# Start-up of the block: input loads, first weight splits, first-norm scaling, and the division of the adaptive-modulation sums between the PE and Vector engines

A Trainium2 kernel in raw Bass, reviewed for correctness before it was run.

## The reference

~~~python
import jax, jax.numpy as jnp
from jax import lax
import numpy as np
D_MODEL = 1024
BATCH = 1
SEQ = 1024
DEPTH = 1
CHUNK = 64
RET_HEADS = 8
RET_DQK = 64
RET_DV = 128
SB_HEADS = 8
SB_DH = 64
SB_BLOCK = 128
D_FF = 4 * D_MODEL
ROPE_BASE = 10000.0
EPS = 1e-6
RET_QK = RET_HEADS * RET_DQK
RET_V = RET_HEADS * RET_DV
SB_W = SB_HEADS * SB_DH
IN_SPLITS = (RET_QK, RET_QK, RET_V, RET_V, SB_W, SB_W, SB_W, D_MODEL, D_MODEL)
D_IN = 2 * RET_QK + 2 * RET_V + 3 * SB_W + 2 * D_MODEL
kernel_name = "hybrid_retention_stickbreaking_block"
def rmsnorm(x, g):
    xf = x.astype(jnp.float32)
    y = xf * lax.rsqrt(jnp.mean(xf * xf, axis=-1, keepdims=True) + EPS)
    return y * g
def modulate(h, shift, scale):
    return h * (1.0 + scale[:, None, :]) + shift[:, None, :]
def rotary(x, pos):
    d = x.shape[-1]
    inv_freq = ROPE_BASE ** (-jnp.arange(0, d, 2, dtype=jnp.float32) / d)
    ang = pos.astype(jnp.float32)[..., None] * inv_freq
    cos = jnp.cos(ang)[:, :, None, :]
    sin = jnp.sin(ang)[:, :, None, :]
    x1, x2 = x[..., : d // 2], x[..., d // 2:]
    return jnp.concatenate([x1 * cos - x2 * sin, x1 * sin + x2 * cos], axis=-1)
def retention(q, k, v, pos):
    B, S = q.shape[0], q.shape[1]
    nc = S // CHUNK
    q = rotary(q.astype(jnp.float32), pos)
    k = rotary(k.astype(jnp.float32), pos) * (RET_DQK ** -0.5)
    v = v.astype(jnp.float32)
    log_gamma = jnp.log1p(-(2.0 ** (-5.0 - jnp.arange(RET_HEADS, dtype=jnp.float32))))
    qc = q.reshape(B, nc, CHUNK, RET_HEADS, RET_DQK)
    kc = k.reshape(B, nc, CHUNK, RET_HEADS, RET_DQK)
    vc = v.reshape(B, nc, CHUNK, RET_HEADS, RET_DV)
    idx = jnp.arange(CHUNK, dtype=jnp.float32)
    intra_decay = jnp.exp(jnp.abs(idx[:, None] - idx[None, :])[None] * log_gamma[:, None, None])
    scores = jnp.einsum('bnihd,bnjhd->bnhij', qc, kc) * intra_decay
    intra = jnp.einsum('bnhij,bnjhe->bnihe', scores, vc)
    k_to_end = jnp.exp((CHUNK - 1.0 - idx)[:, None] * log_gamma[None, :])
    kv = jnp.einsum('bnjhd,jh,bnjhe->nbhde', kc, k_to_end, vc)
    chunk_decay = jnp.exp(CHUNK * log_gamma)[None, :, None, None]
    def step(state, kv_n):
        return state * chunk_decay + kv_n, state
    _, s_prev = lax.scan(step, jnp.zeros(kv.shape[1:], jnp.float32), kv)
    q_from_start = jnp.exp((idx + 1.0)[:, None] * log_gamma[None, :])
    cross = jnp.einsum('bnihd,ih,nbhde->bnihe', qc, q_from_start, s_prev)
    return (intra + cross).reshape(B, S, RET_HEADS, RET_DV)
def stick_breaking(q, k, v):
    S = q.shape[1]
    scale = SB_DH ** -0.5
    q = q.astype(jnp.float32)
    k = k.astype(jnp.float32)
    v = v.astype(jnp.float32)
    outs = []
    for blk in range(S // SB_BLOCK):
        t0 = blk * SB_BLOCK
        t1 = t0 + SB_BLOCK
        z = jnp.einsum('bthd,bshd->bhts', q[:, t0:t1], k[:, :t1]) * scale
        t_idx = t0 + jnp.arange(SB_BLOCK)
        s_idx = jnp.arange(t1)
        valid = s_idx[None, :] < t_idx[:, None]
        log_1m = jnp.where(valid, -jax.nn.softplus(z), 0.0)
        log_stick = lax.cumsum(log_1m, axis=3, reverse=True) - log_1m
        a = jnp.where(valid, jnp.exp(jax.nn.log_sigmoid(z) + log_stick), 0.0)
        outs.append(jnp.einsum('bhts,bshd->bthd', a, v[:, :t1]))
    return jnp.concatenate(outs, axis=1)
def setup_inputs(seed: int = 0) -> dict:
    key = jax.random.key(seed)
    ks = jax.random.split(key, 18)
    nrm = jax.random.normal
    f32 = jnp.float32
    x = nrm(ks[0], (BATCH, SEQ, D_MODEL), f32)
    c = nrm(ks[1], (BATCH, D_MODEL), f32)
    offset = jax.random.randint(ks[2], (BATCH, 1), 0, 256, dtype=jnp.int32) * CHUNK
    positions = (offset + jnp.arange(SEQ, dtype=jnp.int32)[None, :]).astype(jnp.int32)
    ada_w = nrm(ks[3], (DEPTH, D_MODEL, 6 * D_MODEL), f32) * D_MODEL ** -0.5
    ada_b = 0.01 * nrm(ks[4], (DEPTH, 6 * D_MODEL), f32)
    pre_mix_g = 1.0 + 0.02 * nrm(ks[5], (DEPTH, D_MODEL), f32)
    post_mix_g = 1.0 + 0.02 * nrm(ks[6], (DEPTH, D_MODEL), f32)
    pre_ffn_g = 1.0 + 0.02 * nrm(ks[7], (DEPTH, D_MODEL), f32)
    post_ffn_g = 1.0 + 0.02 * nrm(ks[8], (DEPTH, D_MODEL), f32)
    w_in = nrm(ks[9], (DEPTH, D_MODEL, D_IN), f32) * D_MODEL ** -0.5
    ret_gn_g = 1.0 + 0.02 * nrm(ks[10], (DEPTH, RET_V), f32)
    w_ret_branch = nrm(ks[11], (DEPTH, RET_V, D_MODEL), f32) * RET_V ** -0.5
    w_sb_branch = nrm(ks[12], (DEPTH, SB_W, D_MODEL), f32) * SB_W ** -0.5
    w_out = nrm(ks[13], (DEPTH, D_MODEL, D_MODEL), f32) * D_MODEL ** -0.5
    w_ff1 = nrm(ks[14], (DEPTH, D_MODEL, D_FF), f32) * D_MODEL ** -0.5
    w_ff2 = nrm(ks[15], (DEPTH, D_FF, D_MODEL), f32) * D_FF ** -0.5
    return {"x": x, "c": c, "positions": positions, "ada_w": ada_w, "ada_b": ada_b,
            "pre_mix_g": pre_mix_g, "post_mix_g": post_mix_g, "pre_ffn_g": pre_ffn_g,
            "post_ffn_g": post_ffn_g, "w_in": w_in, "ret_gn_g": ret_gn_g,
            "w_ret_branch": w_ret_branch, "w_sb_branch": w_sb_branch, "w_out": w_out,
            "w_ff1": w_ff1, "w_ff2": w_ff2}
def reference(x, c, positions, ada_w, ada_b, pre_mix_g, post_mix_g, pre_ffn_g, post_ffn_g,
              w_in, ret_gn_g, w_ret_branch, w_sb_branch, w_out, w_ff1, w_ff2):
    out_dtype = x.dtype
    B, S, _ = x.shape
    split_pts = [int(p) for p in np.cumsum(IN_SPLITS)[:-1]]
    h_res = x.astype(jnp.float32)
    for l in range(DEPTH):
        mod = jax.nn.silu(c.astype(jnp.float32)) @ ada_w[l] + ada_b[l]
        sh1, sc1, gt1, sh2, sc2, gt2 = jnp.split(mod, 6, axis=-1)
        h = modulate(rmsnorm(h_res, pre_mix_g[l]), sh1, sc1)
        proj = h @ w_in[l]
        q_r, k_r, v_r, g_r, q_s, k_s, v_s, a_r, a_s = jnp.split(proj, split_pts, axis=-1)
        ret = retention(q_r.reshape(B, S, RET_HEADS, RET_DQK),
                        k_r.reshape(B, S, RET_HEADS, RET_DQK),
                        v_r.reshape(B, S, RET_HEADS, RET_DV), positions)
        mu = jnp.mean(ret, axis=-1, keepdims=True)
        var = jnp.mean(jnp.square(ret - mu), axis=-1, keepdims=True)
        ret = (ret - mu) * lax.rsqrt(var + EPS) * ret_gn_g[l].reshape(RET_HEADS, RET_DV)
        ret = jax.nn.silu(g_r) * ret.reshape(B, S, RET_V)
        sb = stick_breaking(q_s.reshape(B, S, SB_HEADS, SB_DH),
                            k_s.reshape(B, S, SB_HEADS, SB_DH),
                            v_s.reshape(B, S, SB_HEADS, SB_DH)).reshape(B, S, SB_W)
        mixed = (jax.nn.sigmoid(a_r) * (ret @ w_ret_branch[l])
                 + jax.nn.sigmoid(a_s) * (sb @ w_sb_branch[l]))
        y = mixed @ w_out[l]
        h_res = h_res + gt1[:, None, :] * rmsnorm(y, post_mix_g[l])
        h2 = modulate(rmsnorm(h_res, pre_ffn_g[l]), sh2, sc2)
        f = jnp.square(jax.nn.relu(h2 @ w_ff1[l])) @ w_ff2[l]
        h_res = h_res + gt2[:, None, :] * rmsnorm(f, post_ffn_g[l])
    return h_res.astype(out_dtype)
_drawn_inputs = setup_inputs
def setup_inputs(seed=0):
    import zlib
    import numpy as np
    out = dict(_drawn_inputs(seed))
    spreads = {}
    factors = {'ada_b': 3.199,
     'pre_mix_g': 3.441,
     'post_mix_g': 4.805,
     'pre_ffn_g': 53.121,
     'post_ffn_g': 81.11,
     'ret_gn_g': 60.729}
    for name, (base, spread) in spreads.items():
        noise = np.random.default_rng([zlib.crc32(name.encode()), seed]).standard_normal(out[name].shape)
        drawn = base * np.exp(spread * noise) if base else spread * noise
        out[name] = __import__('jax').numpy.asarray(drawn.astype(out[name].dtype))
    for name, factor in factors.items():
        out[name] = (out[name] * factor).astype(out[name].dtype)
    return out
~~~

## The kernel before

This version passed the check below.

Parts that the change does not touch are left out, as marked.

~~~python
import math
from contextlib import ExitStack
import numpy as np
import concourse.bass as bass
from concourse import mybir
P = 128
D = 1024
S = 1024
T = S // P
KC = D // P
HALF = 512
CHUNK = 64
RET_HEADS, RET_DK, RET_DV = 8, 64, 128
SB_DH = 64
EPS = 1e-6
IN_SPLITS = (512, 512, 1024, 1024, 512, 512, 512, D, D)
PIECE = 2048
RAW = PIECE // 2
STICK_G, STICK_TILES = 2, 16
GATE_G, GATE_TILES = 2, 16
RET_G, RET_TILES = 4, 20
MERGE_G, MERGE_TILES = 4, 8
OUT_G, OUT_TILES = 8, 4
FF_G, FF_TILES = 8, 36
FF_UNITS, FF_PRODS, FF_EVS = 11, 7, 32
PC_STICK = 0
PC_GATE = PC_STICK + 3 * STICK_G
PC_RET = PC_GATE + 3 * GATE_G
PC_MERGE = PC_RET + 3 * RET_G
PC_OUT = PC_MERGE + 2 * MERGE_G
PC_FF = PC_OUT + OUT_G
PIECES = PC_FF + 4 * FF_G
TL_STICK = 1
TL_GATE = TL_STICK + STICK_G * STICK_TILES
TL_RET = TL_GATE + GATE_G * GATE_TILES
TL_MERGE = TL_RET + RET_G * RET_TILES
TL_OUT = TL_MERGE + MERGE_G * MERGE_TILES
TL_FF = TL_OUT + OUT_G * OUT_TILES
EA_STICK = 0
EA_GATE = EA_STICK + 16 * STICK_G
EA_RET = EA_GATE + 8 * GATE_G
EA_MERGE = EA_RET + 8 * RET_G
EA_OUT = EA_MERGE + 4 * MERGE_G
EA_FF = EA_OUT + OUT_TILES * OUT_G
EV_GATE = 0
EV_RET = EV_GATE + 8 * GATE_G
EV_MERGE = EV_RET + 12 * RET_G
ADA_V = 8
RAW_STICK = 0
RAW_STICK_IT = 6
RAW_GATE = RAW_STICK + STICK_G * RAW_STICK_IT
RAW_RET = RAW_GATE + 6 * GATE_G
RAW_MERGE = RAW_RET + 6 * RET_G
RAW_OUT = RAW_MERGE + 4 * MERGE_G
RAW_FF = RAW_OUT + 2 * OUT_G
C_C, C_PREMIX, C_PREFFN, C_ADAB, C_GN = 0, 8, 16, 24, 72
C_KDEC, C_ROW2, C_ROW, C_CHUNK, C_FREQ, C_END = 80, 88, 96, 104, 108, 140
MIX = [(c, slice(0, S)) for c in range(6)] + [(c, slice(th * HALF, (th + 1) * HALF)) for th in range(2) for c in (6, 7)]
UNITS = tuple(u for i in range(T) for u in ([(i, 0, i + 1, True)] if i < 4 else [(i, i - 3, i + 1, True), (i, 0, i - 3, False)]))
N_UNITS = len(UNITS)
ALL_UNITS = 4 * N_UNITS
FIRST_UNIT = tuple(k for k, u in enumerate(UNITS) if u[3])
LAST_UNIT = tuple(k for k, u in enumerate(UNITS) if u[1] == 0)
STICK_TILE = ([("q", 0, 0), ("k", 0, 0)] +
# ... lines 65 to 68 left out
TILE_AT = {t: n for n, t in enumerate(STICK_TILE)}
SLOT_FREE = {TILE_AT["k", 0, 1]: 2, TILE_AT["v", 0, 7]: 3, TILE_AT["k", 1, 1]: 4, TILE_AT["k", 2, 1]: 5, TILE_AT["v", 1, 7]: 6, TILE_AT["k", 3, 1]: 7}
LOW_AFTER = tuple(sum(t[0] in "qk" for t in STICK_TILE[:n]) for n in range(len(STICK_TILE) + 1))
STICK_BESIDE = {
    0: ((2, 0, 8), (3, 0, 8)), 1: ((4, 0, 8), (5, 0, 8)), 2: ((6, 0, 8),), 3: ((7, 0, 8), (8, 0, 8)), 4: ((9, 0, 8),),
    5: ((10, 0, 4),), 6: ((10, 4, 8),), 7: ((11, 0, 8),), 8: ((12, 0, 4),), 9: ((12, 4, 8),), 10: ((13, 0, 8),),
    12: ((14, 0, 5),), 13: ((14, 5, 8), (15, 0, 3)), 14: ((15, 3, 8),), 15: ((16, 0, 4),), 16: ((16, 4, 8),), 17: ((17, 0, 4),),
    18: ((17, 4, 8),), 19: ((18, 0, 8),), 20: ((19, 0, 8),), 21: ((20, 0, 8),), 22: ((21, 0, 8),),
    24: ((22, 0, 5),), 25: ((22, 5, 8), (23, 0, 3)), 26: ((23, 3, 8),), 27: ((24, 0, 8),), 28: ((25, 0, 8),), 29: ((26, 0, 4),),
    30: ((26, 4, 8),), 31: ((27, 0, 8),), 32: ((28, 0, 4),), 33: ((28, 4, 8),), 34: ((29, 0, 8),),
    36: ((30, 0, 5),), 37: ((30, 5, 8), (31, 0, 3)), 38: ((31, 3, 8),), 39: ((32, 0, 4),), 40: ((32, 4, 8),), 41: ((33, 0, 4),),
    42: ((33, 4, 8),), 43: ((34, 0, 4),), 44: ((34, 4, 8),), 45: ((35, 0, 4),), 46: ((35, 4, 8),)}
CHUNKS_AFTER = {1: (8, 9, 10), 2: (11, 12, 13), 3: (14, 15)}
ADA_PE = (2, 5, 8, 11, 14, 15)
ADA_RING = 3
ADA_ORDER = (1, 0, 2, 4, 3, 5)
TT = ((0, 0), (1, 0), (0, 1), (1, 1))
P1, P4, P6, P5, P7, P3, P2 = range(7)
P_FSLOT = (0, 1, 2, 0, 1, 2, 0)
P_WSLOT = (0, 1, 2, 3, 0, 1, 2)
H_ORDER = ((0, 0), (0, 1), (1, 0), (1, 1), (2, 0), (2, 1), (3, 1), (3, 0))
H_TOKENS = tuple((c, th) for th in range(2) for c in range(4))
C_FREE = (28 - FF_TILES, 32 - FF_TILES, 0, 24 - FF_TILES)
W_FREE = (2, 4, 6, 8, 12, 16, 20)
W_FREE_TOKENS = (5, 6, 7, 8, 12, 16, 20)
F_FREE = (0, 28 - FF_TILES, 32 - FF_TILES, 12, 16, 20, 24)
# ... lines 95 to 107 left out
def build_block(nc, x, wstream, ada, ada_rows, smalls, pos, ident, maskd, dprime, adab, postg, out, m1_dram, mods, x2_dram):
    f32, f32r, bf16, i32 = mybir.dt.float32, mybir.dt.float32r, mybir.dt.bfloat16, mybir.dt.int32
    ALU, ACT = mybir.AluOpType, mybir.ActivationFunctionType
    ds = bass.ds
    ctx = ExitStack()
    with ctx:
        def sem(name):
            return ctx.enter_context(nc.semaphore(name))
        def sb(name, shape, dt, c=ctx):
            return c.enter_context(nc.sbuf_tensor(name, shape, dt))
# ... lines 118 to 209 left out
        ps = ctx.enter_context(nc.psum_tensor("ps", [P, 8, HALF], f32))
# ... lines 211 to 215 left out
        def chunk_bank(u):
            return ps[:, 2 + u % 6 if u < 8 else 4 + (u - 8) % 3, :]
        def x_slot(i):
            return xs[:, (i + 4) % T, :]
        def ada_bank(v, hv):
            return px[0:1, (0, 2, 0, 0)[v] + hv, :]
        def qk_bank(t):
            return ps[:, (6, 7, 0, 1, 2, 3, 6, 7)[t], 0:256]
        def tile_bank(n):
            return ps[:, n, :] if n < 2 else ps[:, 3, :] if n % 2 == 0 else ps[:, 7, :]
        def z_bank(x, w):
            return ps[:, x % 3, 0:w]
        smalls_in, x_rows_in, c_ready = sem("smalls_in"), [sem(f"x_rows_in{n}") for n in range(6)], sem("c_ready")
        raw_full = [sem("raw_full0"), sem("raw_full1")]
        zero_set = sem("zero_set")
        w_split, stick_whi, out_whi = sem("w_split"), sem("stick_whi"), sem("out_whi")
        gemm_done = sem("gemm_done")
        ev_act, ev_dve = sem("ev_act"), sem("ev_dve")
        ada_sum, n1_sc = sem("ada_sum"), sem("n1_sc")
        ada_acc, ada_row_in = sem("ada_acc"), [sem(f"ada_row_in{n}") for n in range(ADA_RING)]
        ada_mm, ada_ev, mods_out = sem("ada_mm"), sem("ada_ev"), sem("mods_out")
        act_own, dve_own = sem("act_own"), sem("dve_own")
# ... lines 238 to 262 left out
        def _(sp):
            def load(src, slot, after):
                if after is not None:
                    sp.wait_ge(*after)
                sp.dma_start(raw[:, slot, :], src).then_inc(raw_full[slot], 16)
            xv = x.rearrange("(t p) d -> p t d", p=P)
            def x_load(n, lo, hi):
                sp.dma_start(xs[:, (lo + 4) % T:(hi + 3) % T + 1, :], xv[:, lo:hi, :]).then_inc(x_rows_in[n], 16)
            def ada_load(n, lo, hi):
                sp.dma_start(ada_s[:, lo:hi, :], ada[lo:hi, :, :].rearrange("k p n -> p k n")).then_inc(ada_in[n], 16)
            load(wstream[0, :, :], 0, None)
            load(wstream[1, :, :], 1, None)
            x_load(0, 0, 2)
            x_load(1, 2, 4)
            for n in range(ADA_V - 1):
                ada_load(n, 2 * n, 2 * n + 2)
            for n in range(ADA_V - 1, ADA_V + 1):
                ada_load(n, n + 7, n + 8)
            def piece_in(n):
                for h in range(2):
                    load(wstream[2 * n + h, :, :], h, (w_split, 4 * n + 2 * h - 2))
            def ada_rows_in(lo, hi):
                for m in range(lo, hi):
                    if m >= ADA_RING:
                        sp.wait_ge(ada_acc, m - ADA_RING + 1)
                    sp.dma_start(ada_r[:, m % ADA_RING, :], ada_rows[m, :, :]).then_inc(ada_row_in[m % ADA_RING], 16)
            piece_in(1)
            for n in range(2, 6):
# ... lines 291 to 308 left out
            def ff_second(g, b, after):
                sp.wait_ge(*after)
                sp.dma_start(w2[:, b, :], unit(g, 4 + b)).then_inc(w2_in[b], 16)
            for c in range(2):
                load(unit(0, c), c, (w_split, 4 * PC_FF - 2 + 2 * c))
            for c in range(2, 4):
                load(unit(0, c), c - 2, (ff_wlo, c - 1))
            sp.wait_ge(gemm_done, TL_FF)
            sp.dma_start(xb[:, 3, :], x.rearrange("(t p) d -> p t d", p=P)[:, 7, :]).then_inc(x_in[2], 16)
            for b in range(4):
                ff_second(0, b, (gemm_done, TL_FF))
# ... lines 320 to 328 left out
            for t in range(T):
                sp.wait_ge(fin_ready, t + 1)
                sp.dma_start(ov[:, t, :], y[:, t, :]).then_inc(out_done, 16)
            sp.wait_ge(out_done, 16 * T)
        @block.gpsimd
        def _(pool):
            def piece(n, use, slot, free):
                if free is not None:
                    pool.wait_ge(gemm_done, free)
                for h in range(2):
                    part = slice(h * RAW, (h + 1) * RAW)
                    pool.wait_ge(raw_full[h], 16 * use)
                    nc.gpsimd.tensor_tensor(w_hi[:, slot, part], raw[:, h, :], zero[:, 0:1].broadcast_to([P, RAW]), ALU.add).then_inc(w_split, 1)
                    pool.wait_ge(w_split, 4 * n + 2 * h + 1)
                    nc.gpsimd.tensor_tensor(w_lo[:, slot, part], raw[:, h, :], w_hi[:, slot, part].bitcast(f32),
                                            ALU.subtract).then_inc(w_split, 1)
            nc.gpsimd.memset(zero[:, :], 0.0).then_inc(zero_set, 1)
            pool.wait_ge(zero_set, 1)
            piece(0, 1, 0, TL_STICK)
            piece(1, 2, 1, TL_STICK)
            for n in range(2, PC_GATE + 2):
                for h in range(2):
                    part = slice(h * RAW, (h + 1) * RAW)
                    pool.wait_ge(stick_whi, 2 * (n - 2) + h + 1)
                    nc.gpsimd.tensor_tensor(w_lo[:, n % 2, part], raw[:, h, :], w_hi[:, n % 2, part].bitcast(f32),
                                            ALU.subtract).then_inc(w_split, 2)
            for j, free in ((2, 4), (3, 8), (4, 16), (5, 20)):
                piece(PC_GATE + j, RAW_GATE // 2 + j + 1, j % 2, TL_GATE + free)
            with pool.Fori(0, RET_G // 2) as g:
                for j, slot, free in ((0, 0, -4), (1, 1, 0), (2, 0, 8), (3, 1, 16), (4, 0, 20), (5, 1, 28)):
                    piece(PC_RET + 6 * g + j, RAW_RET // 2 + 6 * g + j + 1, slot,
                          TL_RET + 2 * RET_TILES * g + free)
            with pool.Fori(0, MERGE_G) as g:
# ... lines 362 to 366 left out
            for j in range(5, OUT_G):
                for h in range(2):
                    part = slice(h * RAW, (h + 1) * RAW)
                    pool.wait_ge(out_whi, 2 * (j - 5) + h + 1)
                    nc.gpsimd.tensor_tensor(w_lo[:, j % 2, part], raw[:, h, :], w_hi[:, j % 2, part].bitcast(f32),
                                            ALU.subtract).then_inc(w_split, 2)
            def add(out_, in0, in1, op):
                return nc.gpsimd.tensor_tensor(out_, in0, in1, op)
            def low(g, u, slot, src):
                pool.wait_ge(ff_whi, FF_UNITS * g + u + 1)
                add(w_lo4[:, slot, :], src, w_hi4[:, slot, :].bitcast(f32), ALU.subtract).then_inc(ff_wlo, 1)
            def ff_group(g):
                first = isinstance(g, int)
                low(g, 4 + P1, 0, b11)
                pool.wait_ge(w2_in[1], 16 * g + 16)
                pool.wait_ge(ff_wlo, FF_UNITS * g + 4 + P1 + 1)
                add(b11, b12, b11, ALU.subtract).then_inc(ff_t, 1)
                if first:
                    pool.wait_ge(x2_root, T)
                pool.wait_ge(w2_in[3], 16 * g + 16)
                pool.wait_ge(ff_t, 4 * g + 1)
                add(t2, b22, b11, ALU.subtract).then_inc(ff_t, 1)
                if not first:
                    pool.wait_ge(ff_lo, FF_PRODS * g)
                pool.wait_ge(w2_in[2], 16 * g + 16)
                pool.wait_ge(ff_t, 4 * g + 2)
                add(t4, t2, b21, ALU.subtract).then_inc(ff_t, 1)
                add(b12, b22, b12, ALU.subtract).then_inc(ff_t, 1)
# ... lines 395 to 400 left out
                for c in range(2):
                    low(g, FF_UNITS + c, c, raw[:, c, :])
                pool.wait_ge(ff_wlo, FF_UNITS * g + FF_UNITS + 2)
            for c in range(4):
                low(0, c, c, raw[:, c % 2, :])
# ... lines 406 to 417 left out
        def _(pe):
# ... lines 419 to 441 left out
                    if free(t) is not None:
                        pe.wait_ge(*free(t))
                    tile(bank(t),
                         lambda k: (xh[:, k, t * P:(t + 1) * P], xl[:, k, t * P:(t + 1) * P]),
                         lambda k: tuple(w[:, slot, k * cols:(k + 1) * cols] for w in (w_hi, w_lo)),
                         chunks, ready=ready if t == tiles[0] else None)
                    if after:
                        after(t)
            pe.sem_inc(gemm_done, 1)
            pe.wait_ge(smalls_in, 64)
            pe.wait_ge(dve_own, 1)
            def x_transposed(u):
                th, c = divmod(u, KC)
                if u in (0, 8):
                    pe.wait_ge(n1_x, 4 * (th + 1))
                if u in (6, 7):
                    pe.wait_ge(n1_split, 2 * (u - 5))
                if u >= 11:
                    pe.wait_ge(n1_split, 2 * (u - 2))
# ... lines 461 to 463 left out
                last.then_inc(n1_tr, 1)
            def ada_columns(v, rows_, vector, start, stop):
                for c in range(KC):
                    last = nc.tensor.matmul(ps[:, 0, v * KC + c:v * KC + c + 1], rows_[:, c * P:(c + 1) * P], vector,
                                            start=(start and c == 0), stop=stop, skip_group_check=True)
                return last
            def ada_slice(n):
                v, k = divmod(n, ADA_V)
                if n == 2:
                    pe.wait_ge(c_ready, 2)
                pe.wait_ge(ada_in[n // 2 if n < 15 else 8], 16)
                return ada_columns(v, ada_s[:, n, :], silu_c[:, k:k + 1], n == 2, n == 15)
            def ada_summed(v):
                pe.wait_ge(ada_sum, 6 if v == 0 else 10)
                return ada_columns(v, sg[:, v, :, :].rearrange("p h n -> p (h n)"), ones[:, 0:1], False, v == 0)
            ada_slice(2)
            for u in range(6):
                x_transposed(u)
            ada_slice(5)
            ada_summed(0)
            ada_slice(8)
            ada_slice(11)
            ada_slice(14)
            ada_summed(1)
            ada_slice(15).then_inc(ada_mm, 1)
            def passes(outp, hi, lo, r_hi_, r_lo_, start, stop):
                nc.tensor.matmul(outp, hi, r_hi_, start=start, stop=False)
                nc.tensor.matmul(outp, hi, r_lo_, start=False, stop=False)
                return nc.tensor.matmul(outp, lo, r_hi_, start=False, stop=stop)
            def scores(U):
                G, k = divmod(U, N_UNITS)
                i, b0, b1, diagonal = UNITS[k]
                w = (b1 - b0) * P
                if k in (0, 4):
# ... lines 498 to 508 left out
                if diagonal:
                    for h in range(2):
                        nc.tensor.matmul(z_bank(2 * U + h, w)[:, w - P:w], id_b[:, :], msk_b[:, :], start=False, stop=True).then_inc(z_done, 1)
            def weights_transposed(U):
                _, b0, b1, _ = UNITS[U % N_UNITS]
# ... lines 514 to 520 left out
            def times_v(U):
# ... lines 522 to 524 left out
                I = T * G + i
# ... lines 526 to 538 left out
            def stick_tile(n, k0=0, k1=KC):
# ... lines 540 to 542 left out
                if k0 == 0:
                    pe.wait_ge(w_split, 4 * piece + 4)
                    if n >= 4:
                        pe.wait_ge(*((ev_act, EA_STICK + n - 1) if STICK_TILE[n - 2][0] in "va" else (qk_low, LOW_AFTER[n - 1])))
# ... lines 547 to 556 left out
            def gate_tile(j):
                m, th = TT[j]
                pe.wait_ge(w_split, 4 * (PC_GATE + 1) + 4)
                if j < 3:
                    pe.wait_ge(sg_done, 4 * ALL_UNITS - 4 + 2 * j)
# ... lines 562 to 588 left out
            def ada_row(v):
# ... lines 590 to 592 left out
                for hv in range(2):
                    last = nc.tensor.matmul(ada_bank(v, hv), ones[:, 0:1], acc[:, v, hv, :], start=True, stop=True)
                last.then_inc(ada_mm, 1)
            for g in range(GATE_G):
                ea, ev = EA_GATE + 8 * g, EV_GATE + 8 * g
# ... lines 598 to 610 left out
            def ret_group(g, sub, it):
# ... lines 612 to 648 left out
                for i in range(T):
                    if i < T - 1:
                        pe.wait_ge(kdec_done, 8 * g + i + 1)
                        if i:
                            pe.wait_ge(state_done, 7 * g + i)
                        nc.tensor.matmul(kv_bank, qk[:, i, P:2 * P], vr[:, i, :], start=True, stop=True).then_inc(kv_done, 1)
                    g_steps(3 * i, 3 * i + 1)
                    pe.wait_ge(st_ready, 8 * g + i + 1)
# ... lines 657 to 782 left out
                        last = nc.tensor.matmul(bank, fl, wh, start=False, stop=(k == 3))
                    last.then_inc(gemm_done, 1)
            ff_group(0)
            with pe.Fori(1, FF_G - 1) as g:
                ff_group(g)
            ff_last(FF_G - 1)
        @block.scalar
        def _(act):
            own = Steps(act, act_own)
            act.dma_start(sm[:, :], smalls[:, :]).then_inc(smalls_in, 16)
            act.dma_start(pos_i[:, :], pos[:, :]).then_inc(smalls_in, 16)
            act.dma_start(id_f[:, :], ident[:, :]).then_inc(smalls_in, 16)
            act.dma_start(msk_f[:, :], maskd[:, :]).then_inc(smalls_in, 16)
            act.wait_ge(smalls_in, 64)
            nc.scalar.activation(silu_c[:, :], sm[:, C_C:C_C + KC], ACT.Sigmoid).then_inc(c_ready, 1)
            act.wait_ge(dve_own, 1)
            def square_x(i):
                if i in (0, 2) or i >= 4:
                    act.wait_ge(x_rows_in[i // 2 if i < 4 else i - 2], 16)
                own(nc.scalar.activation(sq[:, :], x_slot(i), ACT.Square, scale=D ** -0.5, accum_out=tiny[:, i:i + 1]))
            def root_x(th):
                nc.scalar.activation(tiny[:, 16 + 4 * th:20 + 4 * th], tiny[:, 4 * th:4 * th + 4], ACT.Sqrt,
                                     bias=tiny[:, 91:92]).then_inc(n1_root, 1)
            def scale_x(u):
                c = u % KC
                act.wait_ge(n1_tr, u + 1)
                nc.scalar.activation(chunk_bank(u), chunk_bank(u), ACT.Identity, bias=shift1[:, c:c + 1],
                                     scale=scale1[:, c:c + 1]).then_inc(n1_sc, 1)
            for i in range(4):
                square_x(i)
            root_x(0)
            act.wait_ge(ang_ready, 2)
            nc.scalar.activation(sinT[:, :, :], ang[:, :, :], ACT.Sin).then_inc(trig_done, 1)
            nc.scalar.activation(cosT[:, :, :], angk[:, :, :], ACT.Sin, bias=tiny[:, 90:91], scale=-1.0).then_inc(trig_done, 1)
            act.wait_ge(ada_ev, 2)
            for u in range(KC):
                scale_x(u)
                if 2 <= u < 6:
                    square_x(u + 2)
            root_x(1)
            def high(n):
                kind, at, tok = STICK_TILE[n]
                bank = tile_bank(n)
                act.wait_ge(gemm_done, TL_STICK + n + 1)
                if kind == "v":
                    nc.scalar.activation(vs[:, at, tok, :, :].rearrange("p a d -> p (a d)"), bank[:, 0:256], ACT.Copy).then_inc(ev_act, 1)
                elif kind == "a":
                    m, th = TT[tok]
                    nc.scalar.activation(m1s[:, m, th * HALF:(th + 1) * HALF], bank, ACT.Sigmoid).then_inc(ev_act, 1)
                else:
                    nc.scalar.activation(qk_hi[at % 2][:, "qk".index(kind), tok * HALF:(tok + 1) * HALF], bank, ACT.Copy,
                                         scale=SB_DH ** -0.5 if kind == "q" else 1.0).then_inc(ev_act, 1)
            def piece_high(n, h):
                act.wait_ge(raw_full[h], 16 * (n + 1))
                nc.scalar.activation(w_hi[:, n % 2, h * RAW:(h + 1) * RAW], raw[:, h, :], ACT.Copy).then_inc(stick_whi, 1)
            late = None
            high(0)
            high(1)
            for u in CHUNKS_AFTER[1]:
                scale_x(u)
            for U in range(ALL_UNITS + 3):
                if U >= 3 and (U - 3) % N_UNITS in LAST_UNIT:
                    G, k = divmod(U - 3, N_UNITS)
                    i = UNITS[k][0]
                    act.wait_ge(av_done, T * G + i + 1)
                    nc.scalar.activation(sbt_f[:, G, i * P:(i + 1) * P], px[:, 2, 0:P], ACT.Copy).then_inc(sbt_ready, 1)
                if 2 <= U < ALL_UNITS + 2:
                    _, b0, b1, _ = UNITS[(U - 2) % N_UNITS]
                    w = (b1 - b0) * P
                    act.wait_ge(at_tr, U - 1)
                    nc.scalar.activation(aT[:, :, 0:w], px[:, 0:2, 0:w], ACT.Copy).then_inc(at_ready, 1)
                if U < ALL_UNITS:
                    _, b0, b1, _ = UNITS[U % N_UNITS]
                    w = (b1 - b0) * P
                    for h in range(2):
                        z = z_bank(2 * U + h, w)
                        act.wait_ge(z_done, 2 * U + h + 1)
                        nc.scalar.activation(uu[:, U % 2, h, HALF - w:HALF], z, ACT.Sigmoid, scale=-1.0).then_inc(sg_done, 1)
                        nc.scalar.activation(sg[:, U % 2, h, 0:w], z, ACT.Sigmoid).then_inc(sg_done, 1)
                if late is not None:
                    piece_high(late, 1)
# ... lines 864 to 872 left out
            def row_out(v):
                act.wait_ge(ada_mm, 1 + v + 1)
                for hv in range(2):
                    nc.scalar.activation(acc[0:1, v, hv, :], ada_bank(v, hv), ACT.Copy).then_inc(ada_ev, 1)
                act.wait_ge(ada_ev, 2 + 2 * v + 2)
                act.dma_start(mods[v:v + 1, :], acc[0:1, v, :, :].rearrange("p a n -> p (a n)")).then_inc(mods_out, 16)
# ... lines 879 to 895 left out
            def ret_group(g, sub):
                act.dma_start(dp[:, sub, :, :], dprime[ds(g, 1), :, :, :].rearrange("a p h n -> (a p) h n")).then_inc(dp_in[sub], 16)
                tl = TL_RET + RET_TILES * g
                for i in range(T):
                    act.wait_ge(gemm_done, tl + 8 + i + 1)
                    nc.scalar.activation(vr[:, i, :], pg[:, i % 4, 0:256], ACT.Copy).then_inc(ev_act, 1)
                    act.wait_ge(qk_tr, 8 * g + i + 1)
                    nc.scalar.activation(qkT[:, i, :], px[:, i % 2, 0:256], ACT.Copy).then_inc(qkT_ready, 1)
                for i in range(T):
                    act.wait_ge(o_done, 8 * g + i + 1)
                    nc.scalar.activation(qk[:, i, :].rearrange("p (h n) -> p h n", h=2),
                                         o_banks, ACT.Copy).then_inc(o_copied, 1)
                act.wait_ge(rvar_ready, 2 * g + 2)
                nc.scalar.activation(tiny[:, 48:64], tiny[:, 32:48], ACT.Sqrt).then_inc(rroot_done, 1)
                for j in range(4):
                    act.wait_ge(gemm_done, tl + 16 + j + 1)
# ... lines 912 to 914 left out
                for u in range(4):
                    th, h = divmod(u, 2)
                    act.wait_ge(r_gated, 4 * g + u + 1)
                    nc.scalar.activation(r_hi[:, ds(2 * g + h, 1), th * HALF:(th + 1) * HALF].rearrange("p a n -> p (a n)"),
                                         wide[:, u % 2, :], ACT.Copy).then_inc(r_hi_done, 1)
            with act.Fori(0, RET_G // 2) as it:
                for sub in range(2):
# ... lines 922 to 930 left out
            for u, (c, cols) in enumerate(MIX):
                act.wait_ge(gl_mm, 2 + (12 if u < 6 else 14 if u < 8 else 16))
                nc.scalar.activation(a_hi[:, c, cols], m1[:, c, cols], ACT.Copy).then_inc(mix_hi, 1)
            act.wait_ge(gemm_done, TL_OUT)
            xv = x.rearrange("(t p) d -> p t d", p=P)
# ... lines 936 to 941 left out
            def root_mean_square(src, mean, root, sem, squares=scratch):
                own(nc.scalar.activation(squares, src, ACT.Square, scale=D ** -0.5, accum_out=mean))
                nc.scalar.activation(root, mean, ACT.Sqrt, bias=tiny[:, 91:92]).then_inc(sem, 1)
            def square_y(t):
                act.wait_ge(ev_act, EA_OUT + (16 if t < 4 else 29 + t - 4))
# ... lines 947 to 951 left out
            def scale_h2(u):
                c = u % KC
                act.wait_ge(n2_tr, u + 1)
                nc.scalar.activation(px[:, u % 4, :], px[:, u % 4, :], ACT.Identity, bias=shift2[:, c:c + 1],
                                     scale=scale2[:, c:c + 1]).then_inc(n2_sc, 1)
            def out_high(j, h):
                act.wait_ge(raw_full[h], 16 * (RAW_OUT // 2 + j + 1))
                act.wait_ge(gemm_done, TL_OUT + OUT_TILES * (j - 1))
                nc.scalar.activation(w_hi[:, j % 2, h * RAW:(h + 1) * RAW], raw[:, h, :], ACT.Copy).then_inc(out_whi, 1)
            def ff_high(c):
                act.wait_ge(raw_full[c % 2], 16 * (RAW_FF // 2 + c // 2 + 1))
                act.wait_ge(gemm_done, TL_FF - 4 if c < 2 else TL_FF)
                nc.scalar.activation(w_hi4[:, c, :], raw[:, c % 2, :], ACT.Copy).then_inc(ff_whi, 1)
            act.wait_ge(cols_ready, 1)
            for e in range(OUT_TILES * OUT_G):
# ... lines 967 to 969 left out
                if e % 16 == 0:
                    act.wait_ge(mix_lo, 6 if e == 0 else 10)
                nc.scalar.activation(y[:, 4 * (e // 16) + q, p * 256:(p + 1) * 256], pg[:, e % 4, 0:256], ACT.Copy).then_inc(ev_act, 1)
                if idx == -1:
                    act.wait_ge(gtg_ready, 1)
# ... lines 975 to 1001 left out
            def w_high(slot, src, free, *ready):
                act.wait_ge(*ready)
                act.wait_ge(gemm_done, free)
                nc.scalar.activation(w_hi4[:, slot, :], src, ACT.Copy).then_inc(ff_whi, 1)
            def w_first(g, c):
                w_high(c, raw[:, c % 2, :], TL_FF + FF_TILES * g + C_FREE[c], raw_full[c % 2], 16 * (RAW_FF // 2 + c // 2 + 1) + 32 * g)
# ... lines 1008 to 1014 left out
            def ff_group(g):
# ... lines 1016 to 1019 left out
                def f_high(i, src, *ready):
                    act.wait_ge(*ready)
                    act.wait_ge(gemm_done, tl + F_FREE[i])
                    nc.scalar.activation(f_hi[:, P_FSLOT[i], :, :], src, ACT.Copy).then_inc(ff_hi, 1)
                if not first:
                    w_first(g, 2)
# ... lines 1026 to 1060 left out
            def ff_last(g):
                tl = TL_FF + FF_TILES * g
                def f_high(dst, src, free, sq):
                    act.wait_ge(ff_sq, 8 * g + sq)
                    act.wait_ge(gemm_done, free)
                    nc.scalar.activation(dst, src, ACT.Copy).then_inc(ff_hi, 1)
                w_first(g, 2)
                w_first(g, 3)
# ... lines 1069 to 1095 left out
        @block.vector
        def _(dve):
            own = Steps(dve, dve_own)
            V = nc.vector
            dve.sem_inc(gl_mm, 2)
            V.memset(ones[:, :], 1.0)
            V.memset(tiny[:, 90:91], math.pi / 2)
            V.memset(tiny[:, 91:92], EPS)
            own(V.memset(uu[:, :, :, HALF:HALF + 1], 1.0))
            dve.wait_ge(smalls_in, 64)
            V.tensor_copy(id_b[:, :], id_f[:, :])
            own(V.tensor_copy(msk_b[:, :], msk_f[:, :]))
            own(V.tensor_copy(pos_f[:, :], pos_i[:, :]))
            dve.wait_ge(c_ready, 1)
            V.tensor_tensor(silu_c[:, :], silu_c[:, :], sm[:, C_C:C_C + KC], ALU.mult).then_inc(c_ready, 1)
            dve.wait_ge(c_ready, 2)
            for i in range(T):
                last = V.tensor_scalar(ang[:, i, :], sm[:, C_FREQ:C_FREQ + 32], pos_f[:, i:i + 1], None, ALU.mult)
            own(last)
            big = 1.5 * 2.0 ** 23
            own(V.tensor_scalar(angk[:, :, :], ang[:, :, :], 1.0 / (2 * math.pi), big, ALU.mult, ALU.add))
            own(V.tensor_scalar(angk[:, :, :], angk[:, :, :], big, None, ALU.subtract))
            rest = 2 * math.pi
            for bits in (6, 15, 24, 40):
                part = math.floor(rest * 2.0 ** bits) / 2.0 ** bits if bits < 40 else float(np.float32(rest))
                rest -= part
                own(V.scalar_tensor_tensor(ang[:, :, :], angk[:, :, :], -part, ang[:, :, :], ALU.mult, ALU.add))
            pi = float(np.nextafter(np.float32(math.pi), np.float32(0)))
            V.tensor_scalar(ang[:, :, :], ang[:, :, :], pi, -pi, ALU.min, ALU.max).then_inc(ang_ready, 1)
            dve.wait_ge(ang_ready, 1)
            V.scalar_tensor_tensor(angk[:, :, :], ang[:, :, :], -1.0, ang[:, :, :], ALU.mult, ALU.max).then_inc(ang_ready, 1)
            def norm_x(th):
                dve.wait_ge(n1_root, th + 1)
                a = 4 * th
                own(V.reciprocal(tiny[:, 24 + a:28 + a], tiny[:, 16 + a:20 + a]))
                for i in range(a, a + 4):
                    V.tensor_scalar(x_slot(i), x_slot(i), tiny[:, 24 + i:25 + i], None, ALU.mult).then_inc(n1_x, 1)
            done = 0
            for n in range(2 * ADA_V):
                if n in ADA_PE:
                    continue
                v, k = divmod(n, ADA_V)
                sums = sg[:, v, :, :].rearrange("p h n -> p (h n)")
                dve.wait_ge(ada_in[n // 2], 16)
                if k == 0 or n == 9:
                    last = V.tensor_scalar(sums, ada_s[:, n, :], silu_c[:, k:k + 1], None, ALU.mult)
                else:
                    dve.wait_ge(ada_sum, done)
                    last = V.scalar_tensor_tensor(sums, ada_s[:, n, :], silu_c[:, k:k + 1], sums, ALU.mult, ALU.add)
                last.then_inc(ada_sum, 1)
                done += 1
                if n == 1:
                    norm_x(0)
            dve.wait_ge(ada_mm, 1)
            own(V.tensor_tensor(scale1[:, :], ps[:, 0, 0:KC], sm[:, C_ADAB + 8:C_ADAB + 16], ALU.add))
            V.scalar_tensor_tensor(scale1[:, :], scale1[:, :], 1.0, sm[:, C_PREMIX:C_PREMIX + KC], ALU.add, ALU.mult).then_inc(ada_ev, 1)
            V.tensor_tensor(shift1[:, :], ps[:, 0, KC:2 * KC], sm[:, C_ADAB:C_ADAB + 8], ALU.add).then_inc(ada_ev, 1)
            def split_x(u):
                th, c = divmod(u, KC)
                cols = slice(th * HALF, (th + 1) * HALF)
                dve.wait_ge(n1_sc, u + 1)
                V.tensor_copy(a_hi[:, c, cols], chunk_bank(u)).then_inc(n1_split, 1)
                dve.wait_ge(n1_split, 2 * u + 1)
                V.tensor_tensor(a_lo[:, c, cols], chunk_bank(u), a_hi[:, c, cols].bitcast(f32), ALU.subtract).then_inc(n1_split, 1)
            for u in range(KC):
                split_x(u)
            norm_x(1)
            def low(n):
                kind, at, tok = STICK_TILE[n]
                m, cols = "qk".index(kind), slice(tok * HALF, (tok + 1) * HALF)
                dve.wait_ge(ev_act, EA_STICK + n + 1)
                V.scalar_tensor_tensor(qk_lo[at % 2][:, m, cols], tile_bank(n), 1.0 if m else SB_DH ** -0.5,
                                       qk_hi[at % 2][:, m, cols].bitcast(f32), ALU.mult, ALU.subtract).then_inc(qk_low, 1)
            low(0)
            low(1)
            for u in CHUNKS_AFTER[1]:
                split_x(u)
            pads = 0
            for U in range(ALL_UNITS):
# ... lines 1175 to 1191 left out
                dve.wait_ge(sg_done, 4 * U + 4)
                V.tensor_tensor(sg[:, slot, :, 0:w], sg[:, slot, :, 0:w], uu[:, slot, :, HALF - w + 1:HALF + 1], ALU.mult).then_inc(a_done, 1)
                for n, _, k1 in STICK_BESIDE.get(U, ()):
                    if k1 == KC and STICK_TILE[n][0] in "qk":
# ... lines 1196 to 1350 left out
            own(V.scalar_tensor_tensor(scale2[:, :], scale2[:, :], 1.0, sm[:, C_PREFFN:C_PREFFN + KC], ALU.add, ALU.mult))
            V.tensor_tensor(shift2[:, :], shift2[:, :], sm[:, C_ADAB + 24:C_ADAB + 32], ALU.add).then_inc(cols_ready, 1)
            dve.wait_ge(m1_in, 16)
            with dve.Fori(0, MERGE_G - 1) as g:
# ... lines 1355 to 1513 left out
def kernel(x, c, positions, ada_w, ada_b, pre_mix_g, post_mix_g, pre_ffn_g, post_ffn_g,
# ... lines 1515 to 1517 left out
    A = lambda a: np.asarray(a)
# ... lines 1519 to 1542 left out
    args = [nc.dram_tensor(k, v.shape, mybir.dt.from_np(v.dtype), kind="ExternalInput").ap() for k, v in ins.items()]
    args.append(nc.dram_tensor("out", (S, D), mybir.dt.float32, kind="ExternalOutput").ap())
    for name, shape in (("m1_dram", (P, KC, S)), ("mods", (4, D)), ("x2_dram", (P, T, D))):
        args.append(nc.dram_tensor(name, shape, mybir.dt.float32).ap())
# ... lines 1547 to 1550 left out
~~~

## The change

The change shortens the start of the kernel. The small operands move to the front of the SP queue and the masks get their own semaphore, so the first sigmoid and the rotary angles no longer wait for the identity and the mask. ScalarE takes over the high parts of weight pieces 0 and 1 and the scaling of the first four token tiles. VectorE accumulates all ada slices of the first two vectors except 2 and 10, so the PE runs only two raw slices plus the two column sums.

~~~diff
--- before.py
+++ after.py
@@ -78,9 +78,9 @@
     30: ((26, 4, 8),), 31: ((27, 0, 8),), 32: ((28, 0, 4),), 33: ((28, 4, 8),), 34: ((29, 0, 8),),
     36: ((30, 0, 5),), 37: ((30, 5, 8), (31, 0, 3)), 38: ((31, 3, 8),), 39: ((32, 0, 4),), 40: ((32, 4, 8),), 41: ((33, 0, 4),),
     42: ((33, 4, 8),), 43: ((34, 0, 4),), 44: ((34, 4, 8),), 45: ((35, 0, 4),), 46: ((35, 4, 8),)}
 CHUNKS_AFTER = {1: (8, 9, 10), 2: (11, 12, 13), 3: (14, 15)}
-ADA_PE = (2, 5, 8, 11, 14, 15)
+ADA_PE = (2, 10)
 ADA_RING = 3
 ADA_ORDER = (1, 0, 2, 4, 3, 5)
 TT = ((0, 0), (1, 0), (0, 1), (1, 1))
 P1, P4, P6, P5, P7, P3, P2 = range(7)
@@ -224,9 +224,9 @@
         def tile_bank(n):
             return ps[:, n, :] if n < 2 else ps[:, 3, :] if n % 2 == 0 else ps[:, 7, :]
         def z_bank(x, w):
             return ps[:, x % 3, 0:w]
-        smalls_in, x_rows_in, c_ready = sem("smalls_in"), [sem(f"x_rows_in{n}") for n in range(6)], sem("c_ready")
+        smalls_in, masks_in, n1_recip, x_rows_in, c_ready = sem("smalls_in"), sem("masks_in"), sem("n1_recip"), [sem(f"x_rows_in{n}") for n in range(6)], sem("c_ready")
         raw_full = [sem("raw_full0"), sem("raw_full1")]
         zero_set = sem("zero_set")
         w_split, stick_whi, out_whi = sem("w_split"), sem("stick_whi"), sem("out_whi")
         gemm_done = sem("gemm_done")
@@ -269,8 +269,10 @@
             def x_load(n, lo, hi):
                 sp.dma_start(xs[:, (lo + 4) % T:(hi + 3) % T + 1, :], xv[:, lo:hi, :]).then_inc(x_rows_in[n], 16)
             def ada_load(n, lo, hi):
                 sp.dma_start(ada_s[:, lo:hi, :], ada[lo:hi, :, :].rearrange("k p n -> p k n")).then_inc(ada_in[n], 16)
+            sp.dma_start(sm[:, :], smalls[:, :]).then_inc(smalls_in, 16)
+            sp.dma_start(pos_i[:, :], pos[:, :]).then_inc(smalls_in, 16)
             load(wstream[0, :, :], 0, None)
             load(wstream[1, :, :], 1, None)
             x_load(0, 0, 2)
             x_load(1, 2, 4)
@@ -343,14 +345,12 @@
                     nc.gpsimd.tensor_tensor(w_lo[:, slot, part], raw[:, h, :], w_hi[:, slot, part].bitcast(f32),
                                             ALU.subtract).then_inc(w_split, 1)
             nc.gpsimd.memset(zero[:, :], 0.0).then_inc(zero_set, 1)
             pool.wait_ge(zero_set, 1)
-            piece(0, 1, 0, TL_STICK)
-            piece(1, 2, 1, TL_STICK)
-            for n in range(2, PC_GATE + 2):
+            for n in range(PC_GATE + 2):
                 for h in range(2):
                     part = slice(h * RAW, (h + 1) * RAW)
-                    pool.wait_ge(stick_whi, 2 * (n - 2) + h + 1)
+                    pool.wait_ge(stick_whi, 2 * n + h + 1)
                     nc.gpsimd.tensor_tensor(w_lo[:, n % 2, part], raw[:, h, :], w_hi[:, n % 2, part].bitcast(f32),
                                             ALU.subtract).then_inc(w_split, 2)
             for j, free in ((2, 4), (3, 8), (4, 16), (5, 20)):
                 piece(PC_GATE + j, RAW_GATE // 2 + j + 1, j % 2, TL_GATE + free)
@@ -447,9 +447,9 @@
                          chunks, ready=ready if t == tiles[0] else None)
                     if after:
                         after(t)
             pe.sem_inc(gemm_done, 1)
-            pe.wait_ge(smalls_in, 64)
+            pe.wait_ge(masks_in, 32)
             pe.wait_ge(dve_own, 1)
             def x_transposed(u):
                 th, c = divmod(u, KC)
                 if u in (0, 8):
@@ -471,22 +471,18 @@
                 v, k = divmod(n, ADA_V)
                 if n == 2:
                     pe.wait_ge(c_ready, 2)
                 pe.wait_ge(ada_in[n // 2 if n < 15 else 8], 16)
-                return ada_columns(v, ada_s[:, n, :], silu_c[:, k:k + 1], n == 2, n == 15)
+                return ada_columns(v, ada_s[:, n, :], silu_c[:, k:k + 1], n == 2, False)
             def ada_summed(v):
-                pe.wait_ge(ada_sum, 6 if v == 0 else 10)
-                return ada_columns(v, sg[:, v, :, :].rearrange("p h n -> p (h n)"), ones[:, 0:1], False, v == 0)
+                pe.wait_ge(ada_sum, 7 if v == 0 else 14)
+                return ada_columns(v, sg[:, v, :, :].rearrange("p h n -> p (h n)"), ones[:, 0:1], False, True)
             ada_slice(2)
             for u in range(6):
                 x_transposed(u)
-            ada_slice(5)
             ada_summed(0)
-            ada_slice(8)
-            ada_slice(11)
-            ada_slice(14)
-            ada_summed(1)
-            ada_slice(15).then_inc(ada_mm, 1)
+            ada_slice(10)
+            ada_summed(1).then_inc(ada_mm, 1)
             def passes(outp, hi, lo, r_hi_, r_lo_, start, stop):
                 nc.tensor.matmul(outp, hi, r_hi_, start=start, stop=False)
                 nc.tensor.matmul(outp, hi, r_lo_, start=False, stop=False)
                 return nc.tensor.matmul(outp, lo, r_hi_, start=False, stop=stop)
@@ -788,15 +784,18 @@
             ff_last(FF_G - 1)
         @block.scalar
         def _(act):
             own = Steps(act, act_own)
-            act.dma_start(sm[:, :], smalls[:, :]).then_inc(smalls_in, 16)
-            act.dma_start(pos_i[:, :], pos[:, :]).then_inc(smalls_in, 16)
-            act.dma_start(id_f[:, :], ident[:, :]).then_inc(smalls_in, 16)
-            act.dma_start(msk_f[:, :], maskd[:, :]).then_inc(smalls_in, 16)
-            act.wait_ge(smalls_in, 64)
+            act.dma_start(id_f[:, :], ident[:, :]).then_inc(masks_in, 16)
+            act.dma_start(msk_f[:, :], maskd[:, :]).then_inc(masks_in, 16)
+            act.wait_ge(smalls_in, 32)
             nc.scalar.activation(silu_c[:, :], sm[:, C_C:C_C + KC], ACT.Sigmoid).then_inc(c_ready, 1)
             act.wait_ge(dve_own, 1)
+            def piece_high(n, h):
+                act.wait_ge(raw_full[h], 16 * (n + 1))
+                nc.scalar.activation(w_hi[:, n % 2, h * RAW:(h + 1) * RAW], raw[:, h, :], ACT.Copy).then_inc(stick_whi, 1)
+            piece_high(0, 0)
+            piece_high(0, 1)
             def square_x(i):
                 if i in (0, 2) or i >= 4:
                     act.wait_ge(x_rows_in[i // 2 if i < 4 else i - 2], 16)
                 own(nc.scalar.activation(sq[:, :], x_slot(i), ACT.Square, scale=D ** -0.5, accum_out=tiny[:, i:i + 1]))
@@ -810,11 +809,16 @@
                                      scale=scale1[:, c:c + 1]).then_inc(n1_sc, 1)
             for i in range(4):
                 square_x(i)
             root_x(0)
+            act.wait_ge(n1_recip, 1)
+            for i in range(4):
+                nc.scalar.activation(x_slot(i), x_slot(i), ACT.Copy, scale=tiny[:, 24 + i:25 + i]).then_inc(n1_x, 1)
             act.wait_ge(ang_ready, 2)
             nc.scalar.activation(sinT[:, :, :], ang[:, :, :], ACT.Sin).then_inc(trig_done, 1)
             nc.scalar.activation(cosT[:, :, :], angk[:, :, :], ACT.Sin, bias=tiny[:, 90:91], scale=-1.0).then_inc(trig_done, 1)
+            piece_high(1, 0)
+            piece_high(1, 1)
             act.wait_ge(ada_ev, 2)
             for u in range(KC):
                 scale_x(u)
                 if 2 <= u < 6:
@@ -831,11 +835,8 @@
                     nc.scalar.activation(m1s[:, m, th * HALF:(th + 1) * HALF], bank, ACT.Sigmoid).then_inc(ev_act, 1)
                 else:
                     nc.scalar.activation(qk_hi[at % 2][:, "qk".index(kind), tok * HALF:(tok + 1) * HALF], bank, ACT.Copy,
                                          scale=SB_DH ** -0.5 if kind == "q" else 1.0).then_inc(ev_act, 1)
-            def piece_high(n, h):
-                act.wait_ge(raw_full[h], 16 * (n + 1))
-                nc.scalar.activation(w_hi[:, n % 2, h * RAW:(h + 1) * RAW], raw[:, h, :], ACT.Copy).then_inc(stick_whi, 1)
             late = None
             high(0)
             high(1)
             for u in CHUNKS_AFTER[1]:
@@ -1101,11 +1102,9 @@
             V.memset(ones[:, :], 1.0)
             V.memset(tiny[:, 90:91], math.pi / 2)
             V.memset(tiny[:, 91:92], EPS)
             own(V.memset(uu[:, :, :, HALF:HALF + 1], 1.0))
-            dve.wait_ge(smalls_in, 64)
-            V.tensor_copy(id_b[:, :], id_f[:, :])
-            own(V.tensor_copy(msk_b[:, :], msk_f[:, :]))
+            dve.wait_ge(smalls_in, 32)
             own(V.tensor_copy(pos_f[:, :], pos_i[:, :]))
             dve.wait_ge(c_ready, 1)
             V.tensor_tensor(silu_c[:, :], silu_c[:, :], sm[:, C_C:C_C + KC], ALU.mult).then_inc(c_ready, 1)
             dve.wait_ge(c_ready, 2)
@@ -1123,30 +1122,30 @@
             pi = float(np.nextafter(np.float32(math.pi), np.float32(0)))
             V.tensor_scalar(ang[:, :, :], ang[:, :, :], pi, -pi, ALU.min, ALU.max).then_inc(ang_ready, 1)
             dve.wait_ge(ang_ready, 1)
             V.scalar_tensor_tensor(angk[:, :, :], ang[:, :, :], -1.0, ang[:, :, :], ALU.mult, ALU.max).then_inc(ang_ready, 1)
-            def norm_x(th):
+            dve.wait_ge(masks_in, 32)
+            V.tensor_copy(id_b[:, :], id_f[:, :])
+            own(V.tensor_copy(msk_b[:, :], msk_f[:, :]))
+            def recip_x(th):
                 dve.wait_ge(n1_root, th + 1)
-                a = 4 * th
-                own(V.reciprocal(tiny[:, 24 + a:28 + a], tiny[:, 16 + a:20 + a]))
-                for i in range(a, a + 4):
-                    V.tensor_scalar(x_slot(i), x_slot(i), tiny[:, 24 + i:25 + i], None, ALU.mult).then_inc(n1_x, 1)
+                V.reciprocal(tiny[:, 24 + 4 * th:28 + 4 * th], tiny[:, 16 + 4 * th:20 + 4 * th]).then_inc(n1_recip, 1)
             done = 0
             for n in range(2 * ADA_V):
                 if n in ADA_PE:
                     continue
                 v, k = divmod(n, ADA_V)
                 sums = sg[:, v, :, :].rearrange("p h n -> p (h n)")
                 dve.wait_ge(ada_in[n // 2], 16)
-                if k == 0 or n == 9:
+                if k == 0:
                     last = V.tensor_scalar(sums, ada_s[:, n, :], silu_c[:, k:k + 1], None, ALU.mult)
                 else:
                     dve.wait_ge(ada_sum, done)
                     last = V.scalar_tensor_tensor(sums, ada_s[:, n, :], silu_c[:, k:k + 1], sums, ALU.mult, ALU.add)
                 last.then_inc(ada_sum, 1)
                 done += 1
                 if n == 1:
-                    norm_x(0)
+                    recip_x(0)
             dve.wait_ge(ada_mm, 1)
             own(V.tensor_tensor(scale1[:, :], ps[:, 0, 0:KC], sm[:, C_ADAB + 8:C_ADAB + 16], ALU.add))
             V.scalar_tensor_tensor(scale1[:, :], scale1[:, :], 1.0, sm[:, C_PREMIX:C_PREMIX + KC], ALU.add, ALU.mult).then_inc(ada_ev, 1)
             V.tensor_tensor(shift1[:, :], ps[:, 0, KC:2 * KC], sm[:, C_ADAB:C_ADAB + 8], ALU.add).then_inc(ada_ev, 1)
@@ -1158,9 +1157,12 @@
                 dve.wait_ge(n1_split, 2 * u + 1)
                 V.tensor_tensor(a_lo[:, c, cols], chunk_bank(u), a_hi[:, c, cols].bitcast(f32), ALU.subtract).then_inc(n1_split, 1)
             for u in range(KC):
                 split_x(u)
-            norm_x(1)
+            recip_x(1)
+            dve.wait_ge(n1_recip, 2)
+            for i in range(4, T):
+                V.tensor_scalar(x_slot(i), x_slot(i), tiny[:, 24 + i:25 + i], None, ALU.mult).then_inc(n1_x, 1)
             def low(n):
                 kind, at, tok = STICK_TILE[n]
                 m, cols = "qk".index(kind), slice(tok * HALF, (tok + 1) * HALF)
                 dve.wait_ge(ev_act, EA_STICK + n + 1)
~~~

## The check

The check is the build for the chip, then a run in the instruction-level simulator with its race detector on. The run must end, and the outputs must be finite and agree with the reference within bounds. The ways it can end:

A. it passes
B. a data race: two accesses to the same memory (SBUF, PSUM or DRAM) that nothing orders, a PSUM bank conflict among them
C. a semaphore race: a wait that different increments can meet, or an increment or clear that is not ordered with a wait and can change what the wait sees
D. deadlock or hang: instructions wait on each other for ever, whether the build finds the cycle, the simulator stops, or the run times out
E. NaN or inf turns up in an output or on the way
F. wrong values: finite, but they differ from the reference by more than the check allows
G. a read of memory that was never written or still holds another tile's data, or an access out of bounds
H. the build refuses the kernel: no space, an operand or instruction that the hardware rules do not allow, or a check of the builder such as low-precision accumulation
I. the chip stops the program with an error

## The review, before the run

**Ada slices: least trust.** `ADA_PE = (2, 10)` leaves VectorE with 0, 1, 3–7 and 8, 9, 11–15.

Sum counts agree. There are seven increments per vector, and the PE waits for 7 and 14. Each accumulation waits for `ada_sum >= done`. `k == 0` at n = 0 and n = 8 initialises each half of `sg`.

The load semaphores do not agree. SP loads slices 0–13 in pairs on `ada_in[0..6]`. Then `for n in range(ADA_V - 1, ADA_V + 1): ada_load(n, n + 7, n + 8)` gives two single loads: n = 7 brings slice 14 on `ada_in[7]`, and n = 8 brings slice 15 on `ada_in[8]`.

The PE's `ada_slice` knows this, with `n // 2 if n < 15 else 8`. The VectorE loop says `dve.wait_ge(ada_in[n // 2], 16)`, which for n = 15 is `ada_in[7]`, the semaphore of slice 14. Before the change slice 15 was in `ADA_PE`, so this line never ran for it. Now it does, and in the code shown nothing waits on `ada_in[8]` any more.

A search for another order finds none. Before n = 15 VectorE has waited on `smalls_in`, `dve_own`, `c_ready`, `ang_ready`, `masks_in`, `n1_root`, `ada_sum` and `ada_in[0..7]`. `n1_root >= 1` follows `x_rows_in[0..1]` and raw piece 0 on ScalarE, and no ada load. The two ada loads share the SP queue, but completion of the earlier one says nothing of the later. The Trainium skill's DMA page makes the full completion semaphore the only evidence that data has landed.

The timing is close too. Slice 15 is 512 KiB, about 1.4 µs behind slice 14 at the HBM rate. VectorE spends about 1.2 µs on n = 14 and then reads `ada_s[:, 15, :]`. Even if the bytes land in time, the read and the DMA write are unordered.

**PSUM bank 0.** Only `ada_slice(2)` column 0 has start. Columns 8–15 are overwritten by slice 10 on clear bits, then `ada_summed(1)` adds. `ada_mm` now rides on the last matmul. Safe.

**`smalls_in` and `masks_in`.** Two loads each; every visible wait is for 32, the full count. `id_f` is read by the PE after `masks_in`. `id_b` and `msk_b` are written before the VectorE increments of `n1_split`, which the PE waits on before `scores`. Safe.

**`w_hi` pieces 0 and 1.** `piece_high` increments `stick_whi` in order (0,0), (0,1), (1,0), (1,1), and Pool waits `2 * n + h + 1`. `w_split` still rises by 2 per half, so SP's `4 * n + 2 * h - 2` keeps its meaning. Raw reuse is ordered through Pool's low part, which follows ScalarE's high part. No cycle: piece 1 needs `w_split` 2 and 4, which come from piece 0.

**First-norm scaling.** ScalarE: `root_x(0)`, then `wait_ge(n1_recip, 1)`. VectorE gives that after n = 1, needing `n1_root` 1, already issued, so there is no deadlock.

`n1_x` now has two producers. VectorE's four increments follow `n1_root >= 2`, which comes after ScalarE's four in program order, so the waits for 4 and 8 are unambiguous.

The in-place scale follows the squares, ordered by `own`. The second half waits `n1_recip` 2 before using the reciprocals.

**Build and numerics.** A Copy activation with a per-partition scale is ordinary for ScalarE, and shapes match. The sums are only regrouped, so rounding changes slightly.

**Alternatives.** If slice 15 is late in the simulator, the read meets unwritten NaN bytes. The race detector should still name the unordered access, since the DMA is in flight by then.

Chances: A 4%, B 83%, C 2%, D 2%, E 2%, F 1%, G 4%, H 2%, I 0%.

Forecast: B

## The result

The version failed with a data race.

~~~text
RaceCondition: Single-core race (core 0)
READ(ada_s) without proper synchronization with prior op WRITE(ada_s) that updates ada_in8 to 16, but this READ only waited on ada_in8 >= 0. The prior op is SDMA packets on HWDGE queue of SP (qSPDynamicHW) engines 0,1,2,3,4,5,6,7,8,9,10,11,12,13,14,15 (#14 on engine 0).
Prior Instruction I-66 :  SP DMACopy out=[dt.float32@ada_s_set+15360:[[16384, 128], [1, 1024]]] in=[dt.float32@ada_set+1966080:[[1024, 128], [1, 1024]]] queue=qSPDynamicHW mode=Copy oob_is_err=True cce_op=AluOpType.bypass single_packet=False ant_dge_precooked=True  update:S[ada_in8]+=16
Current Instruction I-10613 : DVE TensorScalarPtr wait:S[ada_sum]>=13 out=[dt.float32@sg_set+1024:[[2048, 128], [1, 1024]]] in=[dt.float32@ada_s_set+15360:[[16384, 128], [1, 1024]], dt.float32@silu_c_set+7:[[8, 128], [1, 1]], dt.float32@sg_set+1024:[[2048, 128], [1, 1024]]] op0=AluOpType.mult reverse0=False op1=AluOpType.add reverse1=False apply_transpose=False is_tensor_scalar_addr=False is_scalar_tensor_tensor=True is_tensor_tensor_scan=False negate_second_output=False  update:S[ada_sum]++1
~~~

## The repair

A later version passed the same check. Against the failing version:

~~~diff
--- before.py
+++ after.py
@@ -1129,19 +1129,19 @@
             def recip_x(th):
                 dve.wait_ge(n1_root, th + 1)
                 V.reciprocal(tiny[:, 24 + 4 * th:28 + 4 * th], tiny[:, 16 + 4 * th:20 + 4 * th]).then_inc(n1_recip, 1)
             done = 0
             for n in range(2 * ADA_V):
                 if n in ADA_PE:
                     continue
                 v, k = divmod(n, ADA_V)
                 sums = sg[:, v, :, :].rearrange("p h n -> p (h n)")
-                dve.wait_ge(ada_in[n // 2], 16)
+                dve.wait_ge(ada_in[n // 2 if n < 15 else 8], 16)
                 if k == 0:
                     last = V.tensor_scalar(sums, ada_s[:, n, :], silu_c[:, k:k + 1], None, ALU.mult)
                 else:
                     dve.wait_ge(ada_sum, done)
                     last = V.scalar_tensor_tensor(sums, ada_s[:, n, :], silu_c[:, k:k + 1], sums, ALU.mult, ALU.add)
                 last.then_inc(ada_sum, 1)
                 done += 1
                 if n == 1:
                     recip_x(0)
~~~

## Why

**The fault.** The load side and the VectorE loop disagree about which semaphore covers ada slice 15.

SP loads slices 0 to 13 in pairs, so slice n for n up to 13 is on `ada_in[n // 2]`. The last two go singly, through `for n in range(ADA_V - 1, ADA_V + 1):` and `ada_load(n, n + 7, n + 8)`. With `ADA_V = 8`, index 7 brings slice 14 on `ada_in[7]` and index 8 brings slice 15 on `ada_in[8]`.

The VectorE loop waits with `dve.wait_ge(ada_in[n // 2], 16)`. For n = 14 that is `ada_in[7]`, which is right. For n = 15 it is again `ada_in[7]`, the semaphore of slice 14.

**Why the old version passed.** It had `ADA_PE = (2, 5, 8, 11, 14, 15)`, so the VectorE loop skipped both single slices and its highest n was 13. The PE read slice 15 through `ada_slice`, whose wait is `ada_in[n // 2 if n < 15 else 8]`. The change set `ADA_PE = (2, 10)`. VectorE then took slices 14 and 15 with the formula that fits only the pairs and slice 14, and `ada_slice(15)` disappeared from the PE.

**The message, decoded.**
- The write is `ada_s_set+15360`, which is 15 × 1024, so it is slice 15. Its source offset 1966080 is 15 × 128 × 1024, which agrees. It updates `ada_in8`.
- The read has `ada_s_set+15360` as its input, `silu_c_set+7` (k = 7) and `sg_set+1024` (v = 1). That is n = 8 + 7 = 15.
- Its `ada_sum` wait is 13. Before n = 15 the loop has run seven slices of the first vector (0, 1, 3 to 7) and six of the second (8, 9, 11 to 14), so `done` is 13.
- "only waited on ada_in8 >= 0" means that the detector credits the read with no wait on that semaphore.

The two single loads leave on the same SP queue. That does not help, because completion of the earlier DMA does not show that the later one has landed.

**The repair.** One line changes: VectorE now waits on `ada_in[n // 2 if n < 15 else 8]`. For n below 15 the wait is as before. For n = 15 it becomes `ada_in[8]` at 16, the full completion count of the DMA that writes slice 15. This adds the missing order between writer and reader, so it is a cure and does not just silence the detector.

The repaired version passed the same check with that as its only difference. The moved small loads, `masks_in`, the `stick_whi` counts for pieces 0 and 1, the ScalarE scaling with `n1_recip`, and the PE sums at 7 and 14 therefore needed no correction for this check.

**What is not settled.** The report names an unordered pair. It does not say whether the bytes of slice 15 had arrived when VectorE read them, nor what the outputs would have been.

## On a chip

Yes, it can do harm: nothing orders the VectorE read after the DMA, and the Trainium skill's page on DMA bandwidth and descriptors says that only the full completion increment shows data has landed. If VectorE wins the race it adds stale SBUF bytes into the second vector's sum, which the code turns into `shift1`, and the result can be wrong without any error. How often the chip would lose this race is not shown.

## The review in hindsight

The forecast and the cause were right. The deciding step was to expand the load loop into concrete pairs of slice and semaphore: "n = 7 brings slice 14 on `ada_in[7]`, and n = 8 brings slice 15 on `ada_in[8]`". The review then set that against the two consumers and saw that the PE's wait had the exception for n = 15 and the VectorE wait did not.

It also checked that the line had never run for slice 15 before, and it looked for another wait that might order the read before it concluded. Its rejection of queue order between the two ada loads agrees with the detector, which credited no wait on `ada_in8`.

The timing estimate, about 1.4 µs against 1.2 µs, did not decide anything: the report names only the missing order, which the review said holds even if the bytes land in time. No run shows those times.

## What to carry to other kernels

When work items move from one engine to another, list for each moved item the semaphore that its load increments and the one that the new consumer waits on. An index formula in a wait may have been correct only for the items that its loop used to reach, so evaluate it at each item that it newly reaches. If the old consumer's wait had a special case for a moved item, check whether the new consumer needs it too. An earlier DMA's semaphore on the same queue does not stand in for the later DMA's own.
